# A change to a kernel

A Trainium2 kernel in raw Bass. Each change is traced through the code before it is run; then its result is given, and at the end why.

## The inputs

From the reference program:

~~~python
D_MODEL = 1024
BATCH = 1
SEQ = 256
DEPTH = 2
N_META = 16
N_A_LAYERS = DEPTH // 2
N_B_LAYERS = DEPTH - N_A_LAYERS
CONV_W = 3
N_HEADS = 8
QK_NOPE_DIM = 128
QK_ROPE_DIM = 64
V_DIM = 128
Q_RANK = 384
KV_RANK = 256
ROPE_THETA = 10000.0
Q_BLOCK = 128
N_GROUPS = 8
EXPERTS_PER_GROUP = 8
N_EXPERTS = N_GROUPS * EXPERTS_PER_GROUP
TOP_K_IN_GROUP = 2
D_EXPERT = 256
EXPERT_BLOCK = 128
NORM_EPS = 1e-6
MIX_WIDTH = 2 * D_MODEL
HEAD_DIM = 128
HGRN_WIDTH = MIX_WIDTH // 2
NSA_WIDTH = MIX_WIDTH - HGRN_WIDTH
HGRN_HEADS = HGRN_WIDTH // HEAD_DIM
NSA_HEADS = NSA_WIDTH // HEAD_DIM
NSA_KV_GROUPS = 2
NSA_HEADS_PER_GROUP = NSA_HEADS // NSA_KV_GROUPS
KV_WIDTH = NSA_KV_GROUPS * HEAD_DIM
N_BRANCHES = 3
HGRN_CHUNK = 64
CMP_BLOCK = 32
CMP_STRIDE = 16
SEL_BLOCK = 64
N_SELECT = 16
WINDOW = 512
ROPE_THETA_2 = 500000.0
ROT_DIM = HEAD_DIM // 4
FORCE_SCORE = 1e4
IN_COLS = sum(IN_SPLITS)
_drawn_inputs = setup_inputs
def setup_inputs(seed=0):
    out = dict(first_inputs(seed))
    for name, value in second_inputs(seed + 1).items():
        if name != "x":
            out[name + "_2"] = value
    return out
def setup_inputs(seed=0):
    import zlib
    import numpy as np
    out = dict(_drawn_inputs(seed))
    spreads = {}
    factors = {'kv_norm_g': 6.676,
     'ckv_norm_g': 6.503,
     'cq_norm_g': 8.0,
     'cmp_pos_k_2': 8.0,
     'cmp_b1_k_2': 64.0,
     'cmp_b1_v_2': 8.0}
    for name, (base, spread) in spreads.items():
        noise = np.random.default_rng([zlib.crc32(name.encode()), seed]).standard_normal(out[name].shape)
        drawn = base * np.exp(spread * noise) if base else spread * noise
        out[name] = __import__('jax').numpy.asarray(drawn.astype(out[name].dtype))
    for name, factor in factors.items():
        out[name] = (out[name] * factor).astype(out[name].dtype)
    return out
~~~

## The kernel

This version passes the check below. Parts that the changes do not touch are left out, as marked.

~~~python
from contextlib import ExitStack
import concourse.bass as bass
from concourse import mybir
F32 = mybir.dt.float32
F32R = mybir.dt.float32r
I32 = mybir.dt.int32
U32 = mybir.dt.uint32
ALU = mybir.AluOpType
ACT = mybir.ActivationFunctionType
AX = mybir.AxisListType.X
P = 128
D = 1024
DC = D // P
META = 16
SEQ = 256
T = META + SEQ
TT = 3
TP = TT * P
# ... lines 19 to 23 left out
G = 8
EG = 8
NE = G * EG
QUADS = NE // 4
SLOT = 32
ROUNDS = -(-T // SLOT)
QU = 12
MLA_SCALE = 192.0 ** -0.5
NSA_SCALE = 128.0 ** -0.5
# ... lines 33 to 46 left out
    at, first = 0, {}
# ... lines 48 to 76 left out
    at, out = 0, {}
# ... lines 78 to 83 left out
    at, out = 0, {}
# ... lines 85 to 90 left out
    at = layer * L2_UNITS
    return [at + FETCHED[m] - 1 for m in MAKES if m[0] == "unit"] + [at + LAST_FETCHED + u for u in range(8)]
CONST = dict(ident=128, ones=128, upper=128, iota=(ROUNDS + 1) * SLOT, rounds=ROUNDS, revidx=8, valid=3,
# ... lines 94 to 100 left out
    at, out = 0, {}
# ... lines 102 to 107 left out
class Turns:
    def __init__(self, eng):
        self.eng, self.seen = eng, {}
    def next(self, sem, k=1):
        self.seen[sem.name] = self.seen.get(sem.name, 0) + k
        self.eng.wait_ge(sem, self.seen[sem.name])
class Chain(Turns):
    def __init__(self, eng, sem):
        super().__init__(eng)
        self.sem = sem
    def link(self, ins, sem=None):
        sem = sem or self.sem
        ins.then_inc(sem, 1)
        self.next(sem)
def build(nc, h_in, consts_in, vecs_in, dense, experts, out):
    with ExitStack() as ctx:
        def sb(name, shape, dt=F32):
            return ctx.enter_context(nc.sbuf_tensor(name, shape, dt))
        def sem(name):
            return ctx.enter_context(nc.semaphore(name))
        def sb_both(name, shape, split=None):
            with nc.sbuf_tensor(name + "_parts", split or shape, F32R) as parts:
# ... lines 130 to 134 left out
        hT = sb("hT", [P, DC, T])
        x2_flat = sb("x2", [P, DC * T])
        x2 = x2_flat[:, 0:DC * SEQ].rearrange("p (c t) -> p c t", c=DC)
        squares = x2_flat[:, :].rearrange("p (c t) -> p c t", c=DC)
        root = sb("root", [P, T])
        eps = sb("eps", [P, 1])
        n_iter = sb("n_iter", [P, 2], I32)
        wng_hi = sb("wng_hi", [P, VEC["wng0"]], F32R)
        n_last = sb("n_last", [P, 2], I32)
        arena, arena_parts = sb_both("arena", [P, ARENA], [P, (DC + 48 + 12) * SEQ])
        psum = ctx.enter_context(nc.psum_tensor("banks", [P, 8, 512], F32))
        flat = psum[:, :, :].rearrange("p b n -> p (b n)")
        def C(name):
            a, n = CONST_AT[name]
            return consts[:, a:a + n]
        def V(name, of=vecs):
            a, n = VEC_AT[name]
            return of[:, a:a + n]
        class Place:
            def __init__(self, at=0, of=None):
                self.at, self.of = at, arena if of is None else of
            def __call__(self, *shape):
                n = 1
                for k in shape:
                    n *= k
                v = self.of[:, self.at:self.at + n]
                self.at += n
                assert self.at <= ARENA, self.at
                if len(shape) == 2:
                    v = v.rearrange("p (a b) -> p a b", a=shape[0])
                if len(shape) == 3:
                    v = v.rearrange("p (a b c) -> p a b c", a=shape[0], b=shape[1])
                return v
        eps_set, tokens_in, const_in = sem("eps_set"), sem("tokens_in"), sem("const_in")
        landed = [sem(f"landed{s}") for s in range(RING)]
        nrm_sq, nrm_sum, nrm_root, nrm_out = (sem(n) for n in ("nrm_sq", "nrm_sum", "nrm_root", "nrm_out"))
        dve_chain, act_chain = sem("dve_chain"), sem("act_chain")
        cv_pe, cv_c, cv_y = sem("cv_pe"), sem("cv_c"), sem("cv_y")
        pr_done, pr_add = sem("pr_done"), sem("pr_add")
        MOE = ("landed0 landed1 landed2 landed3 landed4 landed5 landed6 landed7 landed8 landed9 landed10 landed11 used "
# ... lines 175 to 181 stand in the diff
            "lb_d lb_e pj_done pj_copied ng_done gate_ready sig_done lin_ready ln_done lv_d lv_e lv_kq lv_mm lv_at "
            "av_done o_copied osq osum oroot o_h rope_done kp_ready crope_done csc_done cs_ready ce_done c1_exp c1_ready z_ready "
            "sc_done mx_ready e_done p_ready pt_done pta_copied ptb_copied pv_done o_n "
            "wo_done wo_copied x_new g_hi w_hi w_ready n_new n_hi n_lo oh_hi oh_lo on_hi on_lo").split()}
        stored = sem("stored")
        more = ARENA - (QU - RING) * UNIT
        more_slots = arena[:, more:].rearrange("p (s n) -> p s n", n=UNIT)
        a = Place()
# ... lines 190 to 203 stand in the diff
        ml_kn, ml_qn = ml_kv, ml_q
        ml_o = a(HEADS, T)
        ml_ckvn, ml_cqn = a(2, T), a(3, T)
        ml_kr, ml_krz = a(T), a(2, T)
        ml_v = a(TT, D)
        ml_qr = a(HEADS // 2, T)
        ml_e = [a(3 * P + T), a(3 * P + T)]
        ml_st = [(a(TT), a(TT), a(TT)) for _ in range(2)]
        rest = a.at
        ml_rt = a(4, T)
        a = Place(rest)
# ... lines 215 to 217 left out
        a = Place()
# ... lines 219 to 227 left out
        b_d = hT[:, :, :].rearrange("p c t -> p (c t)")[:, 0:HEADS * SEQ]
        ax = VEC_AT["wr0"][0]
        b_ax = vecs[:, ax:ax + HEADS * P].rearrange("p (h t) -> p h t", h=HEADS)
        a = Place(b_at_0, arena_parts)
# ... lines 232 to 235 left out
        a = Place(over)
        n_kp = [a(32, 2, NCMP), a(32, 2, NCMP)]
        assert a.at <= over + HEADS * SEQ
        a = Place(over)
        n_kc, n_vc, n_crt = a(2, NCMP), a(2, P), a(2, NCMP)
        a = Place(over + HEADS * SEQ)
# ... lines 242 to 250 left out
        def _(sp):
            sp.dma_start(wide(hT[:, :, :]), h_in).then_inc(tokens_in, 16)
# ... lines 253 to 266 left out
            def experts_first(layer, units):
                for u in units:
# ... lines 269 to 273 left out
                    sp.dma_start(to, experts[layer, 0, u]).then_inc(moe_sem[layer][f"landed{u}"], 16)
            def load_experts(layer):
                m = moe_sem[layer]
                experts_first(layer, range(RING))
                sp.wait_ge(route["iter_ready"], layer + 1)
                last = sp.value_load(n_last[0:1, layer:layer + 1], min_val=QUADS - 1, max_val=QUADS * ROUNDS - 1)
                slots = [(n_dense + u) % RING for u in range(RING)]
                with sp.Fori(0, last) as i:
                    for u in range(QU):
                        sp.wait_ge(m["used"], i * QU + (u + 1))
                        to = ring[:, slots[u], :] if u < RING else more_slots[:, u - RING, :]
                        sp.dma_start(to, experts[layer, (i + 1) % QUADS, u]).then_inc(m[f"landed{u}"], 16)
# ... lines 286 to 322 left out
        def _(pe):
            t = Turns(pe)
            n_unit, n_res, n_tile, n_2, n_split = 0, 0, 0, 0, 0
            def mm(o, lhsT, rhs, k, n):
                return pe.matmul(o, lhsT, rhs, start=(k == 0), stop=(k == n - 1))
# ... lines 328 to 347 left out
            def norm_sum(sq, n, w, bank):
                for c in range(n):
                    t.next(nrm_sq)
                    m = mm(psum[:, bank, 0:w], C("ones"), sq[:, c, :], c, n)
                m.then_inc(nrm_sum, 1)
            def normed(n):
                for _ in range(n):
                    t.next(nrm_out)
                    yield
            def residual(src):
                nonlocal n_res
                for u in range(4):
                    w = unit(8, 256)
                    for half in range(2):
                        if n_res >= 2:
                            pe.wait_ge(pr_add, n_res - 1)
                        for k in range(8):
                            m = mm(psum[:, 6 + n_res % 2, 0:T], w[:, k, half * P:half * P + P], src[:, k, :], k, 8)
                        m.then_inc(pr_done, 1)
                        n_res += 1
            def conv():
                t.next(const_in, 32)
                norm_sum(squares, DC, T, 7)
                ready = normed(DC)
                for j in range(4):
                    for part in range(3):
                        w = unit(8, 256)
                        for half in range(2):
                            if j and part == 0:
                                pe.wait_ge(cv_y, 2 * (j - 1) + half + 1)
                            for k in range(8):
                                next(ready, None)
                                m = mm(psum[:, 3 * half + part, 0:T], w[:, k, half * P:half * P + P], cv_n[:, k, :], k, 8)
                            m.then_inc(cv_pe, 1)
                t.next(cv_y, 8)
                residual(cv_yt)
# ... lines 384 to 396 stand in the diff
                        at = 512 + i * D + c * P
                        m = pe.transpose(flat[:, at:at + P], mo_n[:, c, i * P:i * P + P], C("ident"))
                m.then_inc(route["xr_done"], 1)
                pe.wait_ge(route["route_ready"], layer + 1)
                for i in range(TT + 1):
                    n = min(i, TT - 1) + 1
                    for j in range(n):
                        m = mm(psum[:, 7, i * NE:i * NE + NE], C("upper") if j == i else C("ones"), mo_a[:, j, :], j, n)
                m.then_inc(route["rank_done"], 1)
                pe.wait_ge(route["xr_ready"], layer + 1)
                def prep(n):
                    pe.wait_ge(s["st_ready"], n)
                    for c in range(DC):
                        for i in range(TT):
                            m = mm(flat[:, c * P:c * P + P], mo_row[:, i, c * P:c * P + P], wide(mo_st[:, i]), i, TT)
                    m.then_inc(s["prep_done"], 1)
                def combine(i):
                    pe.wait_ge(s["ya_ready"], i + 1)
                    pe.wait_ge(s["yd_ready"], i + 1)
                    pe.wait_ge(s["sw_ready"], i + 1)
                    for c in range(DC):
                        pe.wait_ge(s["add_done"], i * DC + (c if c >= 2 else 1))
                        pe.matmul(psum[:, 6 + c % 2, 0:T], mo_y[:, c * P:c * P + P], mo_sw[:, 0:T],
                                  start=True, stop=True).then_inc(s["cmb_done"], 1)
                prep(1)
                pe.wait_ge(route["iter_ready"], layer + 1)
                n = pe.value_load(n_iter[0:1, layer:layer + 1], min_val=QUADS, max_val=QUADS * ROUNDS)
                with pe.Fori(0, n) as i:
# ... lines 425 to 437 left out
                    for k in range(2):
                        m = pe.transpose(psum[:, 3, k * P:k * P + P], mo_h[:, k * P:k * P + P], C("ident"))
# ... lines 440 to 442 left out
                    for j in range(TT):
                        m = pe.transpose(psum[:, 2, j * P:j * P + P], wide(mo_stw[:, j]), C("ident"))
                    m.then_inc(s["stw_done"], 1)
# ... lines 446 to 454 left out
            def mla():
                norm_sum(squares, DC, T, 5)
                ready = normed(DC)
                w = unit(8, 256)
                for c in range(2):
                    for k in range(8):
                        next(ready, None)
                        m = mm(psum[:, c, 0:T], w[:, k, c * P:c * P + P], ml_kv[:, k, :], k, 8)
                m.then_inc(ml["a_done"], 1)
                ready = normed(DC)
                w = unit(8, 256)
                for c in range(2):
                    for k in range(8):
                        if c:
                            next(ready, None)
                        m = mm(psum[:, 2 + c, 0:T], w[:, k, c * P:c * P + P], (ml_kv, ml_q)[c][:, k, :], k, 8)
                m.then_inc(ml["a_done"], 1)
                norm_sum(ml_sq[:, 0:2], 2, T, 7)
                w = unit(8, 256)
                for c in range(2):
                    for k in range(8):
                        m = mm(psum[:, 4 + c, 0:T], w[:, k, c * P:c * P + P], ml_q[:, k, :], k, 8)
                m.then_inc(ml["a_done"], 1)
                t.next(ml["kr_copied"])
                mm(psum[:, 6, 0:T], C("rotm"), ml_kr, 0, 1).then_inc(ml["krot_done"], 1)
# ... lines 480 to 487 left out
                ready = normed(2)
                w = unit(2, D)
                for h in range(HEADS):
                    b = tile()
                    for k in range(2):
                        next(ready, None)
                        m = mm(psum[:, b, 0:T], w[:, k, h * P:h * P + P], ml_ckvn[:, k, :], k, 2)
                    m.then_inc(ml["pj_done"], 1)
                norm_sum(ml_sq[:, 2:5], 3, T, 7)
                w = unit(2, D)
                for i in range(TT):
                    n = min(P, T - i * P)
                    for half in range(2):
                        b = tile()
                        for k in range(2):
                            m = mm(psum[0:n, b, :], ml_ckvn[:, k, i * P:i * P + n], w[:, k, half * 512:half * 512 + 512], k, 2)
                        m.then_inc(ml["pj_done"], 1)
                ready = normed(3)
                w = unit(3, 512)
                for h in range(HEADS // 2):
                    b = tile()
                    for k in range(3):
                        next(ready, None)
# ... lines 511 to 548 left out
                for h in range(HEADS):
                    pe.wait_ge(ml["p_ready"], h + 1)
                    for j in range(TT):
                        n = min(P, T - j * P)
                        for i in range(j, TT):
                            rows = min(P, T - i * P)
# ... lines 555 to 573 left out
            def layer2(layer):
# ... lines 575 to 675 left out
                for i in range(4):
                    m = mm(psum[:, 4 + i, :], C("ones"), b_d[:, i * 512:i * 512 + 512], 0, 1)
                m.then_inc(b2["osum"], 1)
                def scores(h):
                    if h >= 2:
                        pe.wait_ge(b2["e_done"], HEADS * layer + h - 1)
                    for br, keys in ((0, F_KS), (1, F_KW)):
                        k = b_p[:, keys + h // 4, :]
                        for i, at, n in ((0, 0, P), (1, P, SEQ)):
                            b = 2 * (h % 2) + br
                            mm(psum[:, b, at:at + n], b_p[:, F_NQ + h, i * P:i * P + P], k[:, 0:n], 0, 2)
                            m = pe.matmul(psum[:, b, at + n - P:at + n], C("ident"), C("mask"), start=False, stop=True)
# ... lines 688 to 694 left out
                for i in range(2):
                    for h in range(HEADS):
                        at = (i * HEADS + h) * NCMP
                        m = mm(psum[:, 6, at:at + NCMP], b_p[:, F_NQ + h, i * P:i * P + P], n_kc[:, h // 4, :], 0, 1)
# ... lines 699 to 718 left out
                for h in range(HEADS):
# ... lines 720 to 723 left out
                    for br in range(2):
                        b = 4 + br
                        pe.transpose(psum[:, b, 0:P], e[:, br, 0:P], C("ident"))
                        pe.transpose(psum[:, b, P:2 * P], e[:, br, P:2 * P], C("ident"))
                        pe.transpose(psum[:, b, 2 * P:3 * P], e[:, br, 2 * P:3 * P], C("ident"))
                        m = pe.transpose(psum[0:NCMP, b, 3 * P:4 * P], n_cs[:, br, h * NCMP:h * NCMP + NCMP], C("ident"))
# ... lines 730 to 739 left out
                    mm(o, b_v[:, 4, 0, cut], pt[:, 0, 0:SEQ], 0, 6)
                    mm(o, b_v[:, 5, 0, cut], pt[:, 1, 0:SEQ], 1, 6)
                    mm(o[:, P:SEQ], b_v[:, 4, 1, cut], pt[:, 0, SEQ:SEQ + P], 2, 6)
                    mm(o[:, P:SEQ], b_v[:, 5, 1, cut], pt[:, 1, SEQ:SEQ + P], 3, 6)
                    for i in range(2):
                        m = mm(o[:, i * P:i * P + P], n_vc[0:NCMP, g, :], pt[0:NCMP, i, 3 * P:4 * P], 4 + i, 6)
# ... lines 746 to 756 left out
                norm_sum(b_qe, DC, SEQ, 0)
# ... lines 758 to 761 left out
            norm_sum(squares[:, :, 0:SEQ], DC, SEQ, 0)
# ... lines 763 to 765 left out
        def _(act):
            t = Chain(act, act_chain)
            def square(o, i):
                act.activation(o, i, ACT.Square).then_inc(nrm_sq, 1)
            def norm_root(n, w, bank):
                t.next(nrm_sum)
                act.activation(root[:, 0:w], psum[:, bank, 0:w], ACT.Sqrt, scale=1.0 / n, bias=eps[:, :]).then_inc(nrm_root, 1)
            def copy(o, i):
                return act.activation(o, i, ACT.Copy)
            def conv():
                t.next(tokens_in, 16)
                for c in range(DC):
                    square(squares[:, c, :], hT[:, c, :])
                t.next(eps_set)
                norm_root(D, T, 7)
                for j in range(4):
                    for half in range(2):
                        act.wait_ge(cv_pe, 6 * j + 3 + half)
                        copy(cv_csb[:, half, :], psum[:, 3 * half + 1, 0:T]).then_inc(cv_c, 1)
            def moe(layer):
                s = moe_sem[layer]
# ... lines 787 to 799 stand in the diff
                    copy(wide(mo_xs), flat[:, 0:D]).then_inc(s["xs_ready"], 1)
                tokens(1)
                act.wait_ge(route["iter_ready"], layer + 1)
                n = act.value_load(n_iter[0:1, layer:layer + 1], min_val=QUADS, max_val=QUADS * ROUNDS)
                with act.Fori(0, n) as i:
                    act.wait_ge(s["used"], i * QU + 8)
                    act.activation(mo_silu[:, :], psum[:, 3, 0:256], ACT.Silu).then_inc(s["silu_done"], 1)
                    tokens(i + 2)
                    act.wait_ge(s["stw_done"], i + 2)
                    copy(mo_sw[:, :], psum[:, 2, 0:TP]).then_inc(s["sw_ready"], 1)
                    act.wait_ge(s["used"], i * QU + 10)
                    copy(mo_y[:, 0:512], psum[:, 4, :]).then_inc(s["ya_ready"], 1)
                for c in range(DC):
                    act.wait_ge(s["add_done"], n * DC + (c + 2))
                    if layer:
                        square(squares[:, c, 0:SEQ], hT[:, c, META:T])
                    else:
                        square(squares[:, c, :], hT[:, c, :])
            def mla():
                norm_root(D, T, 5)
                t.next(ml["a_done"])
                for i in range(2):
                    copy(ml_ckv[:, i, :], psum[:, i, 0:T])
                    square(ml_sq[:, i, :], psum[:, i, 0:T])
# ... lines 824 to 830 stand in the diff
                for i in range(2):
                    copy(ml_cq[:, i, :], psum[:, 4 + i, 0:T])
                    square(ml_sq[:, 2 + i, :], psum[:, 4 + i, 0:T])
                square(ml_sq[:, 4, :], ml_cq[:, 2, :])
                to = [(ml_kn[:, h, :], P, T) for h in range(HEADS)]
                to += [(ml_v[0:min(P, T - i * P), i, half * 512:half * 512 + 512], min(P, T - i * P), 512)
                       for i in range(TT) for half in range(2)]
                to += [(ml_qr[:, h, :], P, T) for h in range(HEADS // 2)]
                to += [(ml_qn[:, h, :], P, T) for h in range(HEADS)]
                n_out = 0
                def copy_next(only=None):
                    nonlocal n_out
                    o, rows, w = to[n_out]
                    t.next(ml["pj_done"])
                    copy(o, psum[0:rows, n_out % 4 if only is None else only, 0:w]).then_inc(ml["pj_copied"], 1)
                    n_out += 1
                def exps(h):
                    _, least, total = ml_st[h % 2]
                    t.next(ml["mx_ready"])
                    for i in range(TT):
                        n, keys = min(P, T - i * P), min(T, i * P + P)
                        b, at, to_ = 2 * (h % 2) + i // 2, (0, P, 0)[i], (0, P, 3 * P)[i]
                        m = act.activation(ml_e[h % 2][0:n, to_:to_ + keys], psum[0:n, b, at:at + keys], ACT.Exp,
                                           scale=MLA_SCALE, bias=least[0:n, i:i + 1], accum_out=total[0:n, i:i + 1])
# ... lines 855 to 861 stand in the diff
                exps(1)
                for h in range(HEADS):
                    t.next(ml["pt_done"])
                    pt, b = ml_pt[h % 2], 4 + h % 2
                    copy(pt[:, 0:2 * T - P], psum[:, b, 0:2 * T - P]).then_inc(ml["pt_copied"], 1)
                    n = T - 2 * P
                    copy(pt[0:n, 2 * T - P:2 * T - P + n], psum[0:n, b, 2 * T - P:2 * T - P + n]).then_inc(ml["pt_copied"], 1)
                    if h + 3 < HEADS:
# ... lines 870 to 873 left out
                    copy(ml_o[:, h, :], psum[:, 6, 0:T]).then_inc(ml["o_ready"], 1)
            n_tile = 0
            to_split = [n for layer in range(2) for n in splits_2(layer)]
            def upper(last):
                while to_split and to_split[0] <= last:
# ... lines 879 to 881 left out
                    copy(ring_parts[:, PAIRS_OF_SLOTS + slot, :], ring[:, slot, :]).then_inc(b2["w_hi"], 1)
            def land(what, n, layer, halves=(0, 1), only=None):
# ... lines 884 to 886 left out
                for half in halves if what == "unit" else (0,):
# ... lines 888 to 890 left out
                    if what == "unit":
                        kind, to = UNITS_2[n]
                        o = b_v[:, to, half, :] if kind == "v" else (b_ke if n < U_HF + 4 else b_p)[:, to + half, :]
                        m = copy(o, psum[:, b, 0:SEQ])
                    if what == "rot":
                        if n != U_KS:
                            t.next(b2["rope_done"])
                        m = copy(wide(n_rt[0:32]), psum[0:32, b, :])
                    if what == "c1":
                        act.activation(wide(n_c1[n]), psum[:, b, 0:2 * NCMP], ACT.Identity, bias=V(f"b1{'kv'[n]}{layer}"))\
# ... lines 901 to 904 left out
                        act.activation(wide(n_ce), wide(n_c1[n]), ACT.Exp, scale=-1.0).then_inc(b2["c1_exp"], 1)
                        continue
                    if what == "c2":
                        if n == 0:
                            m = copy(wide(n_kc), psum[:, b, 0:2 * NCMP])
                        else:
                            m = copy(wide(n_vc[0:NCMP]), psum[0:NCMP, b, 0:2 * P])
                    if what == "crot":
                        m = copy(wide(n_crt[0:32]), psum[0:32, b, 0:2 * NCMP])
                    m.then_inc(b2["pj_copied"], 1)
            def layer2(layer):
# ... lines 916 to 920 left out
                norm_root(D, SEQ, 7)
                for c in range(DC):
                    t.next(b2["n_new"])
                    copy(b_ns[0][:, c, :], b_n[:, c, :]).then_inc(b2["n_hi"], 1)
# ... lines 925 to 930 left out
                act.activation(wide(b_k), f, ACT.Sigmoid, scale=-1.0).then_inc(b2["sig_done"], 1)
# ... lines 932 to 939 left out
                half_d = [b_d[:, part * D:part * D + D] for part in range(2)]
# ... lines 941 to 955 left out
                copy(wide(b_ke), flat[:, 2048:4096]).then_inc(b2["o_copied"], 1)
# ... lines 957 to 959 left out
                t.link(act.activation(wide(b_qe), flat[:, 2048:4096], ACT.Ln, scale=1.0 / P, bias=eps[:, :]))
                act.activation(wide(b_qe), wide(b_qe), ACT.Exp, scale=-0.5).then_inc(b2["oroot"], 1)
                def exps(h):
                    _, least, total = n_st[h % 2]
                    t.next(b2["mx_ready"])
                    for br in range(2):
                        for i, at, n in ((0, 0, P), (1, P, SEQ)):
                            c = 2 * br + i
                            m = act.activation(n_e[h % 2][:, br, at:at + n], psum[:, 2 * (h % 2) + br, at:at + n], ACT.Exp,
                                               scale=NSA_SCALE, bias=least[:, c:c + 1], accum_out=total[:, c:c + 1])
# ... lines 970 to 974 left out
                for h in range(HEADS):
# ... lines 976 to 979 left out
                    copy(pt[:, 0, 0:3 * P], psum[:, 4, 0:3 * P]).then_inc(b2["pta_copied"], 1)
                    copy(pt[0:NCMP, 0, 3 * P:4 * P], psum[0:NCMP, 4, 3 * P:4 * P]).then_inc(b2["pta_copied"], 1)
# ... lines 982 to 989 left out
                    if h in HGRN_AT:
                        t.next(b2["o_h"])
                        at = HGRN_AT[h]
                        copy(b_ohs[0][:, 2 * at:2 * at + 2, :], b_p[:, F_HZ + 2 * at:F_HZ + 2 * at + 2, :]).then_inc(b2["oh_hi"], 1)
                    t.next(b2["o_n"])
                    copy(b_ons[0][:, h, :], b_p[:, F_NZ + h, :]).then_inc(b2["on_hi"], 1)
                upper(L2_UNITS * layer + LAST_FETCHED + 4)
                upper(L2_UNITS * layer + LAST_FETCHED + 5)
                for c in range(DC):
# ... lines 999 to 1001 left out
                    copy(b_p[:, c, :], psum[:, c, 0:SEQ]).then_inc(b2["wo_copied"], 1)
                norm_root(D, SEQ, 0)
# ... lines 1004 to 1007 left out
            norm_root(D, SEQ, 0)
# ... lines 1009 to 1013 left out
        def _(gp):
# ... lines 1015 to 1024 left out
            def layer2(layer):
                nonlocal n_2
                t.next(b2["x_new"], DC if layer else 1)
                gates, hi = V(f"wng{layer}"), wng_hi[:, :]
                gp.tensor_copy(hi, gates).then_inc(b2["g_hi"], 1)
                t.next(b2["g_hi"])
                lower(V(f"wng{layer}", vecs_parts), gates, hi)
# ... lines 1032 to 1057 left out
        def _(v):
            t = Chain(v, dve_chain)
            def norm(x, n, w, outs):
                t.next(nrm_root)
                t.link(v.reciprocal(root[:, 0:w], root[:, 0:w]))
                for o, gain, signal in outs:
                    for c in range(n):
                        v.scalar_tensor_tensor(o[:, c, 0:w], x[:, c, :], gain[:, c:c + 1], root[:, 0:w], ALU.mult, ALU.mult)\
                         .then_inc(signal, 1)
                    t.next(signal, n)
            def tt(o, a, b, op, sem=None):
                t.link(v.tensor_tensor(o, a, b, op), sem)
            def ts(o, a, s1, op1, s2=None, op2=None, sem=None):
                t.link(v.tensor_scalar(o, a, s1, s2, op1, op2) if op2 else v.tensor_scalar(o, a, s1, None, op1), sem)
            def stt(o, a, s, b, op1, op2, sem=None):
                t.link(v.scalar_tensor_tensor(o, a, s, b, op1, op2), sem)
            def red(o, a, op, sem=None):
                t.link(v.tensor_reduce(o, a, AX, op), sem)
            def rep(a, n):
# ... lines 1077 to 1086 stand in the diff
                t.next(tokens_in, 16)
                t.next(const_in, 32)
                norm(hT[:, :, :], DC, T, [(cv_n, V("mix0"), nrm_out)])
                cw = V("convw").rearrange("p (k c) -> p k c", k=3)
                for j in range(4):
                    for half in range(2):
                        c = 2 * j + half
                        t.next(cv_c)
                        v.wait_ge(cv_pe, 6 * j + 5 + half)
                        tt(cv_z[:, 2:T + 2], cv_csb[:, half, :], psum[:, 3 * half + 2, 0:T], ALU.mult)
                        ts(cv_t, cv_z[:, 0:T], cw[:, 0, c:c + 1], ALU.mult)
# ... lines 1098 to 1114 stand in the diff
                    red(r1[i], r8[9], ALU.max)
                    tt(oh, r8[9], rep(r1[i], 8), ALU.is_equal)
                gmax, gsum, pg = r1[0], r1[1], r1[2]
                red(gmax, lg[:, :, 0:8], ALU.max)
                tt(r8[1], lg[:, :, 0:8], rep(gmax, 8), ALU.subtract, route["dg_ready"])
                ts(r8[0], r8[1], 0.0, ALU.is_equal)
                grp = r8[3]
                first(grp, r8[0], 9)
                tt(grp, grp, rep(C("valid"), 8), ALU.mult)
                t.next(route["exp_done"])
                red(gsum, r8[2], ALU.add)
                t.link(v.reciprocal(pg, gsum))
                part = flat_tmp.rearrange("p (t g e) -> p t g e", t=TT, g=G)
                tt(part, lg[:, :, 8:72].rearrange("p t (g e) -> p t g e", g=G), rep(grp, 8), ALU.mult)
                red(r8[4], part.rearrange("p t g e -> p t e g"), ALU.add)
                red(r1[3], r8[4], ALU.max)
                tt(r8[5], r8[4], rep(r1[3], 8), ALU.subtract, route["dg_ready"])
                t.next(route["exp_done"])
                prob, one, two = r8[6], r8[7], r8[8]
                red(r1[4], prob, ALU.add)
                t.link(v.reciprocal(r1[4], r1[4]))
                tt(prob, prob, rep(r1[4], 8), ALU.mult)
                red(r1[5], prob, ALU.max)
                tt(r8[0], prob, rep(r1[5], 8), ALU.is_equal)
                first(one, r8[0], 9)
                stt(prob, one, -4.0, prob, ALU.mult, ALU.add)
                red(r1[6], prob, ALU.max)
                tt(r8[0], prob, rep(r1[6], 8), ALU.is_equal)
                first(two, r8[0], 9)
                tt(r1[7], r1[5], r1[6], ALU.add)
                t.link(v.reciprocal(r1[7], r1[7]))
# ... lines 1146 to 1148 left out
                tt(r8[0], one, two, ALU.add)
                tt(one, one, rep(r1[5], 8), ALU.mult)
                tt(two, two, rep(r1[6], 8), ALU.mult)
                tt(one, one, two, ALU.add)
                for o, src, signal in ((mo_w, one, None), (mo_a, r8[0], route["route_ready"])):
                    tt(o.rearrange("p t (g e) -> p t g e", g=G), rep(grp, 8),
                       src.unsqueeze(2).to_broadcast([P, TT, G, 8]), ALU.mult, signal)
                v.wait_ge(route["rank_done"], layer + 1)
# ... lines 1157 to 1169 stand in the diff
                    place = place.unsqueeze(1).unsqueeze(1).to_broadcast([P, TT, 4, SLOT])
                    v.tensor_tensor(mo_st, which, place, ALU.is_equal).then_inc(s["st_ready"], 1)
                def add(i, c):
# ... lines 1173 to 1178 stand in the diff
                    v.wait_ge(s["st_ready"], i + 1)
                    v.wait_ge(s["stw_done"], i + 1)
                    v.tensor_tensor(mo_stw, mo_st, rep(mo_w[:, :, bass.ds((i % QUADS) * 4, 4)], SLOT), ALU.mult)\
                     .then_inc(s["stw_ready"], 1)
                    v.wait_ge(s["prep_done"], i + 1)
                    v.wait_ge(s["stw_ready"], i + 1)
                    slots(((i + 1) % QUADS) * 4, ((i + 1) // QUADS) * SLOT)
# ... lines 1186 to 1190 left out
                    for c in range(DC):
                        add(i, c)
                    v.wait_ge(s["used"], i * QU + QU)
                    v.tensor_copy(mo_y[:, 512:1024], psum[:, 5, :]).then_inc(s["yd_ready"], 1)
                v.wait_ge(s["add_done"], n * DC + 1)
                for c in range(DC):
                    add(n, c)
                v.wait_ge(s["add_done"], n * DC + (DC + 1))
            def rope(x, rot, cos, sin, tmp, sem=None):
                tt(tmp, rot, sin, ALU.mult)
                tt(x, x, cos, ALU.mult)
                tt(x, x, tmp, ALU.add, sem)
            def mla():
# ... lines 1204 to 1206 left out
                t.link(v.memset(ml_krz, 0.0))
                norm(hT[:, :, :], DC, T, [(ml_kv, V("kvg"), nrm_out), (ml_q, V("mix1"), nrm_out)])
                norm(ml_ckv, 2, T, [(ml_ckvn, V("ckvg"), nrm_out)])
                t.next(ml["krot_done"])
                rope(ml_kr, psum[:, 6, 0:T], C("cosm"), C("sinm"), ml_rt[:, 0, :])
                t.link(v.tensor_copy(ml_krz[0:64, 0, :], ml_kr[0:64, :]))
                t.link(v.tensor_copy(ml_krz[64:P, 1, :], ml_kr[64:P, :]), ml["kr_ready"])
                norm(ml_cq, 3, T, [(ml_cqn, V("cqg"), nrm_out)])
                t.next(ml["rot_done"])
                rope(ml_qr, psum[:, 4:8, 0:T], rep_mid(C("cosm"), 4), rep_mid(C("sinm"), 4), ml_rt, ml["q_ready"])
                def maxima(h):
                    mx, least, _ = ml_st[h % 2]
                    t.next(ml["sc_done"])
                    for i in range(TT):
# ... lines 1221 to 1223 left out
                    t.link(m)
                    ts(least, mx, -MLA_SCALE, ALU.mult, sem=ml["mx_ready"])
                maxima(0)
                maxima(1)
                for h in range(HEADS):
                    e, (_, _, total) = ml_e[h % 2], ml_st[h % 2]
                    t.next(ml["e_done"])
                    t.link(v.reciprocal(total, total))
                    for i in range(TT):
                        n, keys, at = min(P, T - i * P), min(T, i * P + P), (0, P, 3 * P)[i]
                        m = v.tensor_scalar(e[0:n, at:at + keys], e[0:n, at:at + keys], total[0:n, i:i + 1], None, ALU.mult)
# ... lines 1235 to 1241 stand in the diff
                tt(b_lbt, lg, rep_mid(b_bl, 2), ALU.subtract, b2["lb_d"])
                t.next(b2["lb_e"])
                tt(b_bl, b_lbt[:, 0], b_lbt[:, 1], ALU.add)
                t.link(v.reciprocal(b_bl, b_bl))
                tt(b_lbt, b_lbt, rep_mid(b_bl, 2), ALU.mult)
                tt(b_lb[:, 0], b_lbt[:, 0], b_lbt[:, 0], ALU.subtract)
                tt(b_lb[:, 1], b_lbt[:, 0], b_lbt[:, 1], ALU.add)
                tt(b_lb[:, 1], b_lb[:, 1], b_lbt[:, 0], ALU.subtract)
                ts(b_lb, b_lb, 0.0, ALU.max)
                ts(b_lbi, b_lb, -1.0, ALU.mult, 1.0, ALU.add)
            def layer2(layer):
# ... lines 1253 to 1255 left out
                norm(x2, DC, SEQ, [(b_n, V(f"pre{layer}"), b2["n_new"])])
                t.link(v.memset(wide(b_at), 0.0), b2["lin_ready"])
                t.next(b2["sig_done"])
                tt(b_g, b_g, rep(b_lbi[:, layer], SEQ), ALU.mult)
                tt(b_g, b_g, rep(b_lb[:, layer], SEQ), ALU.add)
                ts(b_g, b_g, LN_LEAST, ALU.max, sem=b2["lin_ready"])
                tt(b_k, b_k, rep(b_lbi[:, layer], SEQ), ALU.mult)
                t.next(b2["ln_done"])
                for h in range(HEADS):
                    m = v.tensor_tensor_scan(b_b[:, h, :], C("reset"), b_g[:, h, :], 0.0, ALU.mult, ALU.add)
                t.link(m)
                q = b_p[:, F_Q:F_Q + HEADS, :]
                landed_by("unit", 7)
                masks = C("lev").rearrange("p (j t) -> p j t", j=7).bitcast(U32)
                def decay(job, part):
                    b, d = wide(b_b[:, 4 * part:4 * part + 4, :]), b_d[:, part * D:part * D + D]
                    if job < len(LEVELS):
                        n = LEVELS[job]
                        x, o = (y.rearrange("p (k n) -> p k n", n=n) for y in (b, d))
                        ref = x[:, :, n // 2 - 1:n // 2].to_broadcast([P, D // n, n // 2])
# ... lines 1276 to 1279 left out
                    if job == 6:
                        x, o = (y.rearrange("p (k c n) -> p k c n", c=2, n=CHUNK) for y in (b, d))
                        v.tensor_tensor(o[:, :, 0], x[:, :, 0, end:].to_broadcast([P, PAIRS // 2, CHUNK]), x[:, :, 0], ALU.subtract)
                        t.link(v.tensor_copy(o[:, :, 1], x[:, :, 1]), b2["lv_d"])
                        return
                    x, o = (y.rearrange("p (h c n) -> p h c n", c=4, n=CHUNK) for y in (b, d))
                    tt(b_bl[:, 0:4], x[:, :, 0, end], x[:, :, 1, end], ALU.add)
                    v.tensor_tensor(o[:, :, 0], rep(b_bl[:, 0:4], CHUNK), x[:, :, 0], ALU.subtract)
                    v.tensor_tensor(o[:, :, 1], x[:, :, 1, end:].to_broadcast([P, 4, CHUNK]), x[:, :, 1], ALU.subtract)
                    v.tensor_copy(o[:, :, 2], x[:, :, 2])
                    tt(o[:, :, 3], x[:, :, 3], x[:, :, 2, end:].to_broadcast([P, 4, CHUNK]), ALU.add, b2["lv_d"])
                def gather(job):
                    for part in range(2):
                        t.next(b2["lv_mm"])
                        if job == 7:
                            at = 2048 + part * 4 * P
                            t.link(v.tensor_copy(wide(b_ax[:, 4 * part:4 * part + 4, :]), flat[:, at:at + 4 * P]), b2["lv_at"])
                            continue
                        mask = masks[:, job, :] if job < 7 else C("ident").bitcast(U32)
                        at = 2048 + part * D
                        t.link(v.copy_predicated(b_at[:, 8 * part:8 * part + 8, :], rep_mid(mask, 8),
                                                 flat[:, at:at + D].rearrange("p (k t) -> p k t", k=8)), b2["lv_at"])
                def rope_unit(u):
                    landed_by("rot", u)
                    x = b_p[0:32, UNITS_2[u][1]:UNITS_2[u][1] + 2, :]
                    rope(x, n_rt[0:32], rep_mid(C("cosn")[0:32, :], 2), rep_mid(C("sinn")[0:32, :], 2), n_rt[0:32], b2["rope_done"])
                def positions(kv):
                    landed_by("unit", (U_KC, U_VC)[kv])
                    x = b_p[:, (F_KC, F_VC)[kv]:(F_KC, F_VC)[kv] + 2, :]
                    pos = V(f"pos{'kv'[kv]}{layer}").rearrange("p (l o) -> p l o", l=2)
                    for part in range(2):
                        src = x[:, :, 16 * part:16 * part + 16 * NCMP].rearrange("p g (n l) -> p l g n", l=16)
                        at = pos[:, part].unsqueeze(2).unsqueeze(3).to_broadcast([P, 16, 2, NCMP])
                        m = v.tensor_tensor(n_kp[kv][:, 16 * part:16 * part + 16], src, at, ALU.add)
                    t.link(m, b2["kp_ready"])
                for job in range(9):
# ... lines 1316 to 1320 left out
                    for what, n in JOBS[job - 1] if job else []:
                        if what == "rot":
                            rope_unit(n)
                        if what == "c1":
                            t.next(b2["c1_exp"])
                            ts(n_ce, n_ce, 1.0, ALU.add)
                            t.link(v.reciprocal(n_ce, n_ce))
                            tt(n_c1[n], n_c1[n], n_ce, ALU.mult, b2["c1_ready"])
                        if what == "crot":
                            landed_by("crot", 0)
                            rope(n_kc[0:32], n_crt[0:32], rep_mid(C("cosc")[0:32, :], 2), rep_mid(C("sinc")[0:32, :], 2),
# ... lines 1332 to 1334 left out
                    if job < 8:
                        n = (LEVELS + (P, SEQ))[job]
                        for part in range(2):
                            t.next(b2["lv_e"])
                            hs = slice(4 * part, 4 * part + 4)
                            e = b_d[:, part * D:part * D + D].rearrange("p (k n) -> p k n", n=n)
# ... lines 1341 to 1346 left out
                def maxima(h):
# ... lines 1348 to 1353 left out
                    t.link(m)
                    ts(least, mx, -NSA_SCALE, ALU.mult, sem=b2["mx_ready"])
# ... lines 1356 to 1409 left out
                gain = V(f"post{layer}")
# ... lines 1411 to 1413 left out
                for c in range(DC):
                    t.next(dve_chain)
                    v.tensor_tensor(x2[:, c, :], x2[:, c, :], y[:, c, :], ALU.add).then_inc(b2["x_new"], 1)
# ... lines 1417 to 1426 left out
def constants():
# ... lines 1428 to 1453 left out
    def tables(theta, dim, at, heads=1):
        inv = f(theta) ** (-np.arange(0, dim, 2, dtype=f) / f(dim))
        ang = (at.astype(f)[None, :] * inv[:, None]).astype(f)
        rows = np.zeros((2, P, len(at)))
        rows[0, :dim * heads] = np.tile(np.cos(ang.astype(np.float64)), (2 * heads, 1))
        rows[1, :dim * heads] = np.tile(np.sin(ang.astype(np.float64)), (2 * heads, 1))
# ... lines 1460 to 1465 left out
def laid_out(x):
# ... lines 1467 to 1470 left out
    def rows(a):
# ... lines 1472 to 1528 left out
~~~

## The check

Each version is built for the chip and then run in the instruction-level simulator with its race detector on. The run must end, and the outputs must be finite and agree with the reference within bounds. A version can fail by a data race, a semaphore race, a deadlock, NaN or inf, wrong values, a read of memory that it has not written, or a refusal by the build. The simulator fills memory that was never written with NaN and refuses most reads of bytes that still belong to an earlier tile.

## Change 1, to the kernel above

~~~diff
--- before.py
+++ after.py
@@ -175,7 +175,7 @@
                "st_ready stw_ready stw_done prep_done xs_ready sw_ready silu_done h_ready "
                "ht_done ht_ready dn_done ya_ready yd_ready cmb_done add_done").split()
         moe_sem = [{n: sem(f"m{layer}_{n}") for n in MOE} for layer in range(2)]
-        route = {n: sem(n) for n in "lg_done xr_done xr_ready dg_ready exp_done route_ready rank_done iter_ready".split()}
+        route = {n: sem(n) for n in "x_gain lg_done r_root r_ready xr_done xr_ready dg_ready exp_done route_ready rank_done iter_ready".split()}
         ml = {n: sem(f"mla_{n}") for n in ("a_done a_copied kr_copied pj_done pj_copied krot_done kr_ready rot_done q_ready sc_done "
                                            "mx_ready e_done p_ready pt_done pt_copied pv_done o_ready").split()}
         b2 = {n: sem(f"b2_{n}") for n in (
@@ -190,14 +190,14 @@
         cv_n, cv_yt = a(DC, T), a(DC, T)
         cv_csb, cv_z, cv_t = a(2, T), a(T + 2), a(T)
         assert a.at <= more
-        a = Place()
+        a = Place(3 * DC * T)
         mo_n, mo_row = a(DC, TP), a(TT, D)
         mo_xs, mo_st, mo_stw, mo_sw = a(DC, P), a(TT, 4, SLOT), a(TT, 4, SLOT), a(TP)
         mo_silu, mo_h, mo_ht, mo_y = a(2 * P), a(2 * P), a(2, P), a(D)
         mo_rank, mo_w, mo_a, mo_tmp = a(TT, NE), a(TT, NE), a(TT, NE), a(TT, NE)
         r8 = [a(TT, 8) for _ in range(10)]
         r1 = [a(TT) for _ in range(10)]
-        r_c, r_gt, r_n = a(1), a(ROUNDS), a(1)
+        r_c, r_gt, r_n, r_t, mo_lg = a(1), a(ROUNDS), a(1), a(TT), a(TT, 72)
         assert a.at <= more
         a = Place()
         ml_kv, ml_q = a(DC, T), a(DC, T)
@@ -384,13 +384,18 @@
             def moe(layer):
                 s = moe_sem[layer]
                 slots = [(n_unit + u) % RING for u in range(RING)]
-                norm_sum(squares, DC, T, 5)
-                ready = normed(DC)
                 wr = V(f"wr{layer}").rearrange("p (k n) -> p k n", k=8)
                 for i in range(TT):
                     for k in range(8):
-                        next(ready, None)
+                        if i == 0:
+                            t.next(route["x_gain"])
                         m = mm(psum[:, 0, i * 72:i * 72 + 72], mo_n[:, k, i * P:i * P + P], wr[:, k, :], k, 8)
+                for i in range(TT):
+                    n = min(P, T - i * P)
+                    for k in range(8):
+                        if i == 0:
+                            t.next(nrm_sq)
+                        m = mm(psum[0:n, 0, TT * 72 + i:TT * 72 + i + 1], squares[:, k, i * P:i * P + n], C("ones")[:, 0:1], k, 8)
                 m.then_inc(route["lg_done"], 1)
                 for i in range(TT):
                     for c in range(DC):
@@ -787,13 +792,17 @@
                 for c in range(DC):
                     t.next(pr_add)
                     square(squares[:, c, :], hT[:, c, :])
-                norm_root(D, T, 5)
+                act.wait_ge(route["lg_done"], layer + 1)
+                for rows, at, n in ((P, 0, TT - 1), (T - (TT - 1) * P, TT - 1, 1)):
+                    m = act.activation(r_t[0:rows, at:at + n], psum[0:rows, 0, TT * 72 + at:TT * 72 + at + n], ACT.Sqrt,
+                                       scale=1.0 / D, bias=eps[0:rows, :])
+                m.then_inc(route["r_root"], 1)
                 for n in range(2):
                     act.wait_ge(route["dg_ready"], 2 * layer + n + 1)
                     act.activation(wide(r8[2 + 4 * n]), wide(r8[1 + 4 * n]), ACT.Exp).then_inc(route["exp_done"], 1)
                 act.wait_ge(route["xr_done"], layer + 1)
                 for i in range(TT):
-                    m = copy(mo_row[:, i, :], flat[:, 512 + i * D:512 + i * D + D])
+                    m = act.activation(mo_row[:, i, :], flat[:, 512 + i * D:512 + i * D + D], ACT.Copy, scale=r_t[:, i:i + 1])
                 m.then_inc(route["xr_ready"], 1)
                 def tokens(n):
                     act.wait_ge(s["prep_done"], n)
@@ -824,7 +833,7 @@
                 t.next(ml["a_done"])
                 copy(ml_kr[:, :], psum[:, 2, 0:T]).then_inc(ml["kr_copied"], 1)
                 copy(ml_cq[:, 2, :], psum[:, 3, 0:T]).then_inc(ml["a_copied"], 1)
-                act.wait_ge(nrm_out, 4 * DC)
+                act.wait_ge(nrm_out, 3 * DC)
                 norm_root(256, T, 7)
                 t.next(ml["a_copied"])
                 t.next(ml["a_done"])
@@ -855,7 +864,7 @@
                     m.then_inc(ml["e_done"], 1)
                 for k in range(21):
                     if k == HEADS:
-                        act.wait_ge(nrm_out, 4 * DC + 2)
+                        act.wait_ge(nrm_out, 3 * DC + 2)
                         norm_root(384, T, 7)
                     copy_next()
                 exps(0)
@@ -1077,10 +1086,22 @@
                 return a.unsqueeze(len(a.shape)).to_broadcast([*a.shape, n])
             def rep_mid(a, n):
                 return a.unsqueeze(1).to_broadcast([a.shape[0], n, a.shape[1]])
-            def residual():
+            def residual(layer):
+                s = moe_sem[layer]
+                gain = V(f"ffn{layer}")
                 for c in range(DC):
                     t.next(pr_done)
+                    if c == 0:
+                        v.memset(mo_n[:, :, T:TP], 0.0)
+                        v.memset(r_t, 1.0)
+                    if c == 1:
+                        v.memset(mo_sw[:, :], 0.0).then_inc(s["sw_ready"], 1)
+                        v.memset(mo_stw, 0.0).then_inc(s["stw_done"], 1)
+                    if c == 2:
+                        v.memset(mo_y[:, 0:512], 0.0).then_inc(s["ya_ready"], 1)
+                        v.memset(mo_y[:, 512:1024], 0.0).then_inc(s["yd_ready"], 1)
                     tt(hT[:, c, :], hT[:, c, :], psum[:, 6 + c % 2, 0:T], ALU.add, pr_add)
+                    v.tensor_scalar(mo_n[:, c, 0:T], hT[:, c, :], gain[:, c:c + 1], None, ALU.mult).then_inc(route["x_gain"], 1)
             def conv():
                 t.link(v.memset(eps[:, :], EPS), eps_set)
                 t.link(v.memset(cv_z[:, 0:2], 0.0))
@@ -1098,17 +1119,14 @@
                         for k in range(1, 3):
                             stt(cv_t, cv_z[:, k:T + k], cw[:, k, c:c + 1], cv_t, ALU.mult, ALU.add)
                         tt(cv_yt[:, c, :], cv_t, psum[:, 3 * half, 0:T], ALU.mult, cv_y)
-                residual()
+                residual(0)
             def moe(layer):
                 s = moe_sem[layer]
-                v.memset(mo_sw[:, :], 0.0).then_inc(s["sw_ready"], 1)
-                v.memset(mo_stw, 0.0).then_inc(s["stw_done"], 1)
-                v.memset(mo_y[:, 0:512], 0.0).then_inc(s["ya_ready"], 1)
-                v.memset(mo_y[:, 512:1024], 0.0).then_inc(s["yd_ready"], 1)
-                t.link(v.memset(mo_n[:, :, T:TP], 0.0))
-                norm(hT[:, :, :], DC, T, [(mo_n, V(f"ffn{layer}"), nrm_out)])
                 v.wait_ge(route["lg_done"], layer + 1)
-                lg = psum[:, 0, 0:TT * 72].rearrange("p (t n) -> p t n", t=TT)
+                v.wait_ge(route["r_root"], layer + 1)
+                t.link(v.reciprocal(r_t, r_t), route["r_ready"])
+                lg = mo_lg
+                tt(lg, psum[:, 0, 0:TT * 72].rearrange("p (t n) -> p t n", t=TT), rep(r_t, 72), ALU.mult)
                 revidx = rep_mid(C("revidx"), TT)
                 def first(oh, hit, i):
                     tt(r8[9], hit, revidx, ALU.mult)
@@ -1157,13 +1175,6 @@
                 rank = psum[:, 7, 0:TT * NE].rearrange("p (t n) -> p t n", t=TT)
                 stt(mo_tmp, rank, 1.0, mo_a, ALU.add, ALU.mult)
                 ts(mo_rank, mo_tmp, -1.0, ALU.add, sem=s["add_done"])
-                red(r_c, psum[:, 7, TT * NE:TT * NE + NE], ALU.max)
-                ts(r_gt, C("rounds"), r_c[:, 0:1], ALU.is_lt)
-                red(r_n, r_gt, ALU.add)
-                ts(r_n, r_n, float(QUADS), ALU.mult)
-                ts(r_c, r_n, -1.0, ALU.add)
-                t.link(v.tensor_copy(n_last[:, layer:layer + 1], r_c))
-                t.link(v.tensor_copy(n_iter[:, layer:layer + 1], r_n), route["iter_ready"])
                 def slots(quad4, base):
                     which = rep(mo_rank[:, :, bass.ds(quad4, 4)], SLOT)
                     place = C("iota")[:, bass.ds(base, SLOT)]
@@ -1173,6 +1184,13 @@
                     v.wait_ge(s["cmb_done"], i * DC + c + 1)
                     v.tensor_tensor(hT[:, c, :], hT[:, c, :], psum[:, 6 + c % 2, 0:T], ALU.add).then_inc(s["add_done"], 1)
                 slots(0, 0)
+                red(r_c, psum[:, 7, TT * NE:TT * NE + NE], ALU.max)
+                ts(r_gt, C("rounds"), r_c[:, 0:1], ALU.is_lt)
+                red(r_n, r_gt, ALU.add)
+                ts(r_n, r_n, float(QUADS), ALU.mult)
+                ts(r_c, r_n, -1.0, ALU.add)
+                t.link(v.tensor_copy(n_last[:, layer:layer + 1], r_c))
+                t.link(v.tensor_copy(n_iter[:, layer:layer + 1], r_n), route["iter_ready"])
                 v.wait_ge(route["iter_ready"], layer + 1)
                 n = v.value_load(n_iter[0:1, layer:layer + 1], min_val=QUADS, max_val=QUADS * ROUNDS)
                 with v.Fori(0, n) as i:
@@ -1235,7 +1253,7 @@
                     t.link(m, ml["p_ready"])
                     if h + 2 < HEADS:
                         maxima(h + 2)
-                residual()
+                residual(1)
             def bounds():
                 lg = V("lbl").rearrange("p (l c) -> p l c", l=2)
                 tt(b_bl, lg[:, 0], lg[:, 1], ALU.max)
~~~

### Trace

1. Hunks in order.
   - Semaphores: adds `x_gain`, `r_root`, `r_ready` to `route`.
   - Arena: the `mo_*` block starts at `3 * DC * T` instead of 0; adds `r_t` (3 words) and `mo_lg` (216 words).
   - PE `moe`: drops `norm_sum` (bank 5) and `normed`; logits wait on `x_gain`; token sums of squares go to bank 0, columns 216 to 218.
   - ACT `moe`: `norm_root` becomes two Sqrt reads of bank 0 into `r_t`; the row copy gains `scale=r_t`.
   - ACT `mla`: two absolute `nrm_out` waits drop by `DC`.
   - DVE `residual(layer)`: takes over the memsets and writes `mo_n = hT * gain`.
   - DVE `moe`: drops the norm; writes reciprocal and `mo_lg`; moves the iteration count after `slots(0, 0)`.
   - DVE `mla`: calls `residual(1)`.

2. Semaphore names. `x_gain` is incremented by the new `tensor_scalar`, 8 per layer, and waited only by PE through `t.next`: values 1 to 8 in layer 0, 9 to 16 in layer 1. `r_root` gets one increment per layer and DVE waits for `layer + 1`. `r_ready` is linked on DVE. All balance, each with a single incrementing engine.

3. Arena addresses in words, T=272 and TP=384. `3*DC*T` = 6528. Does `mo_n`, now written during the residual, hit a live source? In conv, `cv_n` and `cv_yt` end at 4352, `cv_csb` at 4896, `cv_z` at 5170, `cv_t` at 5442. All lie below 6528. In MLA, `ml_kv, ml_q` fill 0 to 4352 and `ml_o` fills 4352 to 6528. PE's `residual` reads `ml_o` while DVE writes `mo_n` at 6528 to 9600. The ranges touch without overlapping.

4. What of MLA does lie above 6528? `ml_ckvn`, `ml_cqn`, `ml_kr`, `ml_krz` run to 8704, `ml_v` to 11776, `ml_qr` to 12864, `ml_e` to 14176, `ml_st` to 14194, and the other scratch is above that. DVE writes there only after the first `t.next(pr_done)`. That increment sits on a matmul issued after every attention matmul, and the Trainium skill's TensorE page says matmuls start and complete in program order, so reads of `ml_v` and of the transposed probabilities are over. ACT's last writes there were consumed by those matmuls through their semaphores. DVE's own earlier `ml_e` writes carry links. The later memsets of `mo_sw`, `mo_stw`, `mo_y` at 14080 to 16640 have the same cover.

5. Space. The block is 11161 words before the additions and now ends at 6528 + 11161 + 219 = 17908. `assert a.at <= more` decides this. `ARENA`, `RING` and `UNIT` are in omitted lines, so the total cannot be formed. This remains a residual build risk, with no evidence of overflow.

6. DVE residual, c=0: wait `pr_done`; memset pad `mo_n[:, :, 272:384]`; memset `r_t` to 1; linked add into `hT` with `pr_add`; then `tensor_scalar` reads that `hT`. `tt` waits for its own increment, so the read is not stale. The pad memset has no increment: is it ordered before PE's read at i=2? It precedes the c=0 `tensor_scalar` in VectorE's strict FIFO, with a waited instruction between them. PE has waited for all eight `x_gain` values by the end of i=0. That closes it. Trip c=4 reads bank 6 and adds 4 to the completed chunks; c=7 reads bank 7 and gives the eighth. No residual wait depends on `x_gain`, so no cycle forms.

7. PE logits use `mo_n[:, k, ...]` into bank 0, 3 * 72 = 216 columns. Is bank 0 free? After conv, PE waits `cv_y` 8, which follows the bank-0 reads. After MLA, bank 0 held head 6 scores, read before `p_ready`. DVE's concurrent residual reads are in banks 6 and 7. There is no collision.

8. Sums: lhsT is `squares[:, k, i*P:i*P+n]` with n = 128, 128, 16, and rhs is `C("ones")[:, 0:1]`, giving `[n, 1]` at columns 216, 217, 218. Does `start=True` harm the logits? The PSUM page says it clears bits and not data, and every logits group is already closed. Each sum group runs alone through k=7. `nrm_sq` is waited eight times at i=0, matching eight `square` calls; i=1 and i=2 then find every chunk done. ACT's later overwrite of `squares` follows `lg_done`.

9. ACT Sqrt reads rows 0:128 of columns 216 to 217 and rows 0:16 of column 218, precisely the rows written. The remaining rows of `r_t[:, 2]` hold 1.0, because the memset precedes `x_gain`, which precedes `lg_done`. `eps` was waited for in conv. Do ACT and DVE read bank 0 together? DVE waits `r_root` first. PE meanwhile transposes into columns 512 to 3583, banks 1 to 6; bank 6 was last read by the c=6 add, before `x_gain` 8.

10. DVE reciprocal is linked, then `mo_lg` = logits * r. Only one operand is in PSUM. Pad rows give 0 * 1. All later `lg` reads use SBUF `mo_lg`, linked. ACT's row copy reads `r_t` after waiting `dg_ready` of `2*layer+1`, which DVE issues after waiting for `r_ready`, so it sees the reciprocal. A per-partition scale pointer is an operand the ScalarE pages allow. The formula holds: r is per token, so it factors out of the logits and scales each transposed row.

11. Other readers of unnormalised `mo_n`? Printed ones are the logits and transposes; experts use `mo_row` through `mo_xs`. The loop's middle is partly omitted.

12. Memset increments. `sw_ready`, `stw_done`, `ya_ready`, `yd_ready` each keep one initial increment per layer, now earlier. Could another increment meet `ya_ready >= 1` first? ACT's first copy needs `used` 10, later than the DVE memset by way of `x_gain`. `stw_done` 2 comes from PE only in the loop's first trip, again behind the memset.

13. `nrm_out`: conv gives 8, MLA's first norm call gives 16, total 24 = `3 * DC`; ckv adds 2, giving 26 = `3 * DC + 2`. These match both edited waits. Removing `norm_sum`, `norm_root`, `norm` and `normed` takes matching turns from PE, ACT and DVE. The next write of `root` follows DVE progress through the expert loop or MLA.

14. Moved block: `slots(0, 0)` reads linked `mo_rank` and lets PE start `prep(1)` in banks 0 and 1. DVE then reads bank 7 for `r_c`. Could PE overwrite bank 7 in `combine(0)`, c=1, since `add_done` is already 1? PE first passes `wait_ge(route["iter_ready"], layer + 1)`, incremented after that read. `n_last` is linked before `iter_ready`, so SP loads a finished value. Bank 0 was copied to `mo_lg` before `st_ready`. `prep` also follows `xr_ready`, so it does not overwrite bank 1 under ACT.

15. Numerics: fp32 rounding changes order only. A near-tie in the expert choice could flip, but nothing printed suggests one.

16. Weighing: no certain fault appears. The riskiest new access is DVE's `mo_n` write while PE reads `ml_o`; `Place(3 * DC * T)` closes it at the boundary 6528, and `pr_done` covers the buffers above. Remaining doubts are the unseen `more` bound and router ties. The forecast is that the version passes.

Verdict before the run: it passes the check (chance of passing: 86 in 100).

### Result

The version passed the check.

## Why change 1 passed

A near version deadlocked:

~~~text
DeadlockException: Deadlock detected!
simulate(): machine quiescent with 55 timeline(s) still parked — deadlock:
  core 0 I-1317: parked on SemWait { wait: SyncWait { sync_type: semaphore, id: 112, ant_name: Some("nrm_out"), wait_mode: sem_ge_imm, wait_value: Some(25), wait_reg: None }, receive_overhead_ns: 29 }
  core 0 I-275: parked on SemWait { wait: SyncWait { sync_type: semaphore, id: 190, ant_name: Some("mla_pj_done"), wait_mode: sem_ge_imm, wait_value: Some(8), wait_reg: None }, receive_overhead_ns: 0 }
[cut]
~~~

From that version to this one:

~~~diff
--- before.py
+++ after.py
@@ -834,5 +834,5 @@
                 copy(ml_kr[:, :], psum[:, 2, 0:T]).then_inc(ml["kr_copied"], 1)
                 copy(ml_cq[:, 2, :], psum[:, 3, 0:T]).then_inc(ml["a_copied"], 1)
-                act.wait_ge(nrm_out, 4 * DC)
+                act.wait_ge(nrm_out, 3 * DC)
                 norm_root(256, T, 7)
                 t.next(ml["a_copied"])
@@ -865,5 +865,5 @@
                 for k in range(21):
                     if k == HEADS:
-                        act.wait_ge(nrm_out, 4 * DC + 2)
+                        act.wait_ge(nrm_out, 3 * DC + 2)
                         norm_root(384, T, 7)
                     copy_next()
~~~

The change takes one norm of `DC` chunks out of `moe`, so `nrm_out` counts 8 fewer by the time MLA waits on it. Before MLA's first absolute wait, conv gives 8 and the call with `ml_kv` and `ml_q` gives 16. That is 24, exactly `act.wait_ge(nrm_out, 3 * DC)`. The norm into `ml_ckvn` adds 2, giving 26 for `3 * DC + 2`.

These waits stand before ACT rewrites `root`, which DVE reads.

The near version waits for `4 * DC` = 32 there. Only 24 can arrive, because the next increments need `norm_root(256, T, 7)`, which stands behind the wait. The message shows I-1317 parked on `nrm_out` at 25. That is likely PE in `ready = normed(2)`, whose own count stands at 24. The ACT wait itself is not among the printed lines, and the message does not name the owner of the `mla_pj_done` wait. The deciding rule comes from the code: an absolute wait must not ask for more increments than can be issued without it.

The other exposed place is `mo_n`, written during the residual. `Place(3 * DC * T)` starts it at word 6528, where `ml_o` ends, and `t.next(pr_done)` precedes writes over the MLA buffers above. A simulator pass settles nothing about the chip.

The trace in hindsight. The forecast was right. Step 13 decided it: its recount gives 8 + 16 = 24 and then 26, matching both edited waits, and the near version's deadlock bears out the first of them; by the recount its ACT never reached the second. Steps 3 and 4 give the other needed order: `ml_o` ends at 6528, and the buffers above are free after `pr_done`. Step 16 named the `mo_n` write as riskiest; the near run shows the `nrm_out` values were at least as exposed. The result settles the open space bound of step 5, which rested on left-out `ARENA`, `RING` and `UNIT`, and the router near-tie doubt of step 15 for the checked inputs. Step 11 rested partly on the left-out middle of the expert loop.

To carry over. When a change removes a producer of a semaphore that lives across phases, recount every later absolute `wait_ge` on it, and check that the increments it asks for do not stand behind that same wait.
